# A change to a kernel

A Trainium2 kernel in Tile. Each change is traced through the code before it is run; then its result is given, and at the end why.

## The inputs

From the reference program:

~~~python
D_MODEL = 1024
BATCH = 1
SEQ = 512
DEPTH = 2
GRID_W = 64
CTX_LEN = 256
EPS = 1e-6
F32 = jnp.float32
MIX_WIDTH = D_MODEL
GROUP_W = MIX_WIDTH // 4
A_WIDTH = GROUP_W
A_HD = 64
A_HEADS = A_WIDTH // A_HD
MLP_CHUNK = 128
B_WIDTH = GROUP_W
B_HD = 64
B_HEADS = B_WIDTH // B_HD
GATE_RANK = 16
GATE_TEMP = 16.0
GLA_CHUNK = 64
C_WIDTH = GROUP_W
S5_IN = 16
S5_GROUPS = C_WIDTH // S5_IN
S5_STATE = 64
DT_MIN = 1e-3
DT_MAX = 1e-1
D_WIDTH = GROUP_W
MLA_HEADS = 4
MLA_NOPE = 64
MLA_ROPE = 32
MLA_V = D_WIDTH // MLA_HEADS
MLA_Q_RANK = 224
MLA_KV_RANK = 96
ROPE_BASE = 10000.0
Q_BLOCK = 128
D_FF = 2816
CONV_W = 3
A_COLS = 2 * A_WIDTH
B_COLS = 4 * B_WIDTH + 2 * GATE_RANK
C_COLS = C_WIDTH
D_COLS = MLA_Q_RANK + MLA_KV_RANK + MLA_ROPE
IN_COLS = A_COLS + B_COLS + C_COLS + D_COLS
SPLITS = (A_COLS, A_COLS + B_COLS, A_COLS + B_COLS + C_COLS)
kernel_name = "hybrid_headgroup_diffusion_block"
~~~

The reference program's inputs, by name, type and shape:

~~~text
x: float32 [1, 512, 1024]
c: float32 [1, 1024]
ctx: float32 [1, 256, 1024]
c_ctx: float32 [1024]
w_mod: float32 [2, 1024, 6144]
b_mod: float32 [2, 6144]
g_pre_mix: float32 [2, 1024]
g_post_mix: float32 [2, 1024]
g_pre_ffn: float32 [2, 1024]
g_post_ffn: float32 [2, 1024]
w_in: float32 [2, 1024, 2176]
sgu_norm: float32 [2, 4, 64]
sgu_w: float32 [2, 4, 128, 128]
sgu_b: float32 [2, 4, 128]
gla_w_gate: float32 [2, 2, 16, 256]
gla_b_gate: float32 [2, 2, 256]
gla_norm: float32 [2, 4, 64]
s5_a_re: float32 [2, 2, 16, 64]
s5_a_im: float32 [2, 2, 16, 64]
s5_log_dt: float32 [2, 2, 16]
s5_b_re: float32 [2, 2, 16, 64, 16]
s5_b_im: float32 [2, 2, 16, 64, 16]
s5_c_re: float32 [2, 2, 16, 16, 64]
s5_c_im: float32 [2, 2, 16, 16, 64]
s5_d: float32 [2, 16, 16]
s5_w_glu: float32 [2, 256, 256]
s5_b_glu: float32 [2, 256]
mla_q_norm: float32 [2, 224]
mla_w_uq: float32 [2, 224, 384]
mla_kv_norm: float32 [2, 96]
mla_w_ukv: float32 [2, 96, 512]
w_out: float32 [2, 1024, 1024]
ffn_w_up: float32 [2, 1024, 5632]
ffn_conv_w: float32 [2, 3, 5632]
ffn_conv_b: float32 [2, 5632]
ffn_w_down: float32 [2, 2816, 1024]
~~~

## The kernel

This version passes the check below. Parts that the changes do not touch are left out, as marked.

~~~python
from contextlib import nullcontext
from itertools import chain
from types import SimpleNamespace
import numpy as np
import concourse.bass as bass
import concourse.tile as tile
from concourse import mybir
F32 = mybir.dt.float32
F32R = mybir.dt.float32r
I32 = mybir.dt.int32
U8 = mybir.dt.uint8
AF = mybir.ActivationFunctionType
ALU = mybir.AluOpType
AX = mybir.AxisListType
PSUM = bass.MemoryType.PSUM
L = 2
D = 1024
NX, NCX = 512, 256
T = NX + NCX
KT = D // 128
FF = 2816
MFF = FF // 128
EPS = 1e-6
CHUNKS = [6, 6, 6, 4]
NCH = T // 8
KDVE = 5
PB = 3
XK, RK, KS = 4, 7, KT
AHD = 0
# ... lines 30 to 36 stand in the diff
    off, o = {}, 0
    for n, s in sizes:
        off[n] = (o, s)
        o += s
    return off, o
COLS, NCOLS = _offsets([
    ("bmod", 48), ("gpm", 8), ("gqm", 8), ("gpf", 8), ("gqf", 8),
    ("cw0", 44), ("cw1", 44), ("cw2", 44), ("cb", 44),
    ("bgate", 4), ("gnb", 2), ("gna", 2), ("bglu", 2), ("qn", 2), ("kvn", 1),
])
SM, NSM = _offsets([
    ("wsp", 512), ("bsp", 256), ("wuq", 1024), ("wukv", 512), ("wglu", 512), ("wg", 512),
    ("cx", 512), ("cy", 512), ("bre", 512), ("bim", 512), ("are", 32), ("aim", 32), ("ldt", 32),
    ("dd", 64),
])
CST, NCST = _offsets([("ident", 128), ("m2", 64), ("rope", 512), ("pk", 128)])
NC0 = 192
def w_units():
    u, o = {}, 0
    for n in WIN_U:
        c = 128 if n == "ck" else 256
        u["in", n] = (o, 8, c)
        o += 8 * c
    for j in range(4):
        u["out", j] = (o, 8, 256)
        o += 2048
    for m in range(MFF):
        u["up", m] = (o, 8, 256)
        o += 2048
    for c, n in enumerate(CHUNKS):
        for j in range(4):
            u["down", c, j] = (o, n, 256)
            o += n * 256
    return u, o
WU, NW = w_units()
TAG_BUFS = {"pg": 2, "pb2": 1, "pb1": 2, "px2": 1, "pc1": 2, "pd2": 1, "pe2": 2, "pd1": 2, "pf": 6, "pn": 2, "pn4": 1, "pm": 3}
class Net:
    def __init__(self, tc, a):
        self.tc, self.nc, self.a = tc, tc.nc, a
        self.uid = 0
        self.psd = {}
        self.gate = None
        self.uf = {}
    def pool(self, name, bufs=1, space=None, side=None):
        kw = {} if space is None else {"space": space}
        if side:
            kw["side"] = side
        return self.tc.tile_pool(name=name, bufs=bufs, reuse_waits="tile", **kw)
    def t(self, pool, shape, tag, dt=F32, bufs=None):
        self.uid += 1
        bufs = bufs or TAG_BUFS.get(tag)
        kw = {} if bufs is None else {"bufs": bufs}
        return pool.tile(list(shape), dt, tag=tag, name=f"{tag}_{self.uid}", **kw)
# ... lines 90 to 92 left out
    def load_sm(self, l, name, tile_ap, rows=(0, 128)):
        o, n = SM[name]
        self.nc.sync.dma_start(tile_ap, self.a["sm"][l, rows[0]:rows[1], o:o + n])
# ... lines 96 to 101 left out
    def rsqrt_dve(self, pool, src, n, scale, tag):
        stt, ts = self.nc.vector.scalar_tensor_tensor, self.nc.vector.tensor_scalar
        x, t, y = (self.t(pool, [128, n], tag + z) for z in "xty")
        yi = self.t(pool, [128, n], tag + "i", I32)
        ts(x[:], src, scale, EPS, op0=ALU.mult, op1=ALU.add)
        ts(yi[:], x[:].bitcast(I32), -0.5, 1597463007.0, op0=ALU.mult, op1=ALU.add)
        v = yi[:].bitcast(F32)
        for _ in range(3):
            stt(t[:], x[:], -0.5, v, op0=ALU.mult, op1=ALU.mult)
            self.nc.vector.tensor_tensor(t[:], t[:], v, op=ALU.mult)
            stt(y[:], t[:], 1.5, v, op0=ALU.add, op1=ALU.mult)
# ... lines 113 to 134 left out
    def load_w(self, l, key, i, n=1):
        o, nk, c = WU[key]
        w = nk * 128
        raw = self.t(self.wp, [128, 1024], "raw", bufs=4)
# ... lines 139 to 142 left out
        raw = self.load_w(l, key, i)
        return self.split(raw, raw.shape[1] * raw.shape[2], space)
    def h2_space(self):
        return [self.t(self.hp, [128, KT, 256], x, F32R)[:].rearrange("p k t -> p (k t)") for x in ("hh2", "hl2")]
    def split(self, src, n, space=None):
        nc = self.nc
        hi, lo = space or (self.t(self.wp, [128, 1024], x, F32R, bufs=3) for x in ("whi", "wlo"))
# ... lines 150 to 153 left out
        nc.vector.tensor_tensor(lv, src, hv.bitcast(F32), op=ALU.subtract)
# ... lines 155 to 174 left out
    def mod_tile(self, l, m, which=(0, 1), after=None, gate=None):
        raw = self.t(self.wp, [128, D], "rawm", bufs=2)
# ... lines 177 to 183 left out
    def mod_dot(self, l, wt, m, w):
        junk = self.t(self.wp, [128, D], "junk", mybir.dt.bfloat16, bufs=1)
        self.nc.vector.scalar_tensor_tensor(junk[:], wt, 1.0, self.silu[w][:], op0=ALU.mult, op1=ALU.mult,
                                            accum_out=self.modacc[l][:, w, m:m + 1])
    def mod_rows(self, pair, acc, k, halves):
        for q in range(4):
            self.nc.tensor.matmul(acc[32 * q:32 * q + 2, :], self.ct[:, k, :],
                                  halves[q // 2][:, q % 2 * 512:q % 2 * 512 + 512], start=k == 0, stop=k == KT - 1)
# ... lines 192 to 202 left out
    def mod_pair(self, pair, after):
        acc = self.t(self.psp, [128, 512], "pb1")
        self.nc.vector.memset(acc[:], 0.0)
        for k in range(KT):
            tiles = [self.t(self.cp, [128, D], f"silu{w}") if k % 2 == 0 else
                     self.t(self.wp, [128, D], "rawm", bufs=2) for w in range(2)]
# ... lines 209 to 212 left out
            yield
        row = self.t(self.wp, [128, 512], "junk", bufs=1)
# ... lines 215 to 217 left out
        yield
# ... lines 219 to 240 left out
    def square(self, pool, acc, v, x=""):
        sq = self.t(pool, [128, 2, 256], ("nsq" if acc else "nsa") + x, bufs=2 if acc and not x else 1)
# ... lines 243 to 247 left out
    def sums(self, pool, psp, ptag, width, pv, x="", acc=None):
        ps = self.t(psp, [128, width], ptag)
        if acc is None:
            for i in range(KT // 2):
# ... lines 252 to 264 left out
    def pool_copy(self, pool, pb, x=""):
        sb = self.t(pool, [128, 256], "npb" + x, bufs=1)
        self.nc.scalar.copy(sb[:], pb)
        return sb[:]
    def norms(self, l, part, g, yp, xp, pool, psp, store=None, pre=None):
        ps = self.sums(pool, psp, "pn", 512, yp, "o")
        yield
        pb = self.rstd(pool, ps, "o")
        yield
        acc = self.post_norm(l, part, g, yp, xp, pool, pb, pre)
        if store:
            store(g)
        if pre:
            ps = self.sums(pool, psp, "pn", 512, xp, acc=acc)
            yield
            pb = self.rstd(pool, ps)
            yield
            self.modulate(*pre, g, xp, pool, pb)
    def weave(self, script, units, chains):
        units = list(units)
        for s in script:
            if s != "u":
                next(chains[int(s)], None)
            elif units:
                units.pop(0)()
        for u in units:
            u()
        for c in chains:
            for _ in c:
                pass
    def modulate(self, l, part, g, pv, pool, pb, kdve=KDVE):
        nc = self.nc
        self.new_h(g)
        sb = self.pool_copy(pool, pb) if kdve < KT else None
        for k in KORDER:
            xk = pv(k // 2)[:, k % 2, :]
            u = self.t(pool, [128, 256], "nu", bufs=3)
            sh, sc = self.modc(l, part, k, g), self.modc(l, part + 1, k, g)
            hh, hl = self.hh[g][:, k, :], self.hl[g][:, k, :]
            if k >= kdve:
                w = self.t(pool, [128, 256], "nw", bufs=2)
                nc.gpsimd.tensor_tensor(u[:], xk, sb, op=ALU.mult)
                nc.scalar.activation(hh, u[:], AF.Identity, bias=sh, scale=sc)
                nc.scalar.activation(w[:], u[:], AF.Identity, bias=sh, scale=sc)
                nc.gpsimd.tensor_tensor(hl, w[:], hh.bitcast(F32), op=ALU.subtract)
            else:
                nc.vector.scalar_tensor_tensor(u[:], xk, sc, pb, op0=ALU.mult, op1=ALU.mult)
                nc.scalar.activation(hh, u[:], AF.Identity, bias=sh)
                self.hlast = nc.vector.scalar_tensor_tensor(hl, u[:], sh, hh.bitcast(F32), op0=ALU.add,
                                                            op1=ALU.subtract)
    def new_hx(self):
        self.hx = [self.t(self.hp, [128, 2, KT * 256], x, F32R) for x in ("hhx", "hlx")]
    def new_h(self, g):
        if g < 2:
            self.hh[g], self.hl[g] = (v[:, g].rearrange("p (k t) -> p k t", k=KT) for v in self.hx)
        else:
            self.hh[g] = self.t(self.hp, [128, KT, 256], f"hh{g}", F32R)
            self.hl[g] = self.t(self.hp, [128, KT, 256], f"hl{g}", F32R)
    def post_norm(self, l, part, g, yp, xp, pool, pb, squares):
        acc, seen = None, set()
        nc = self.nc
        sb = self.pool_copy(pool, pb, "o")
        for k in KORDER:
            yk, xk = yp(k // 2)[:, k % 2, :], xp(k // 2)[:, k % 2, :]
            u = self.t(pool, [128, 256], "nuo", bufs=2)
            gate = self.modc(l, part, k, g)
            if k >= KDVE:
                nc.gpsimd.tensor_tensor(u[:], yk, sb, op=ALU.mult)
                nc.scalar.activation(u[:], u[:], AF.Copy, scale=gate)
                nc.gpsimd.tensor_tensor(xk, xk, u[:], op=ALU.add)
            else:
                nc.vector.scalar_tensor_tensor(u[:], yk, gate, pb, op0=ALU.mult, op1=ALU.mult)
                nc.vector.tensor_tensor(xk, xk, u[:], op=ALU.add)
            seen.add(k)
# ... lines 339 to 361 stand in the diff
        n = 32
# ... lines 363 to 369 stand in the diff
            return small.setdefault(tag, early[:, len(small) * n:len(small) * n + n])
        are, aim, ldt = sm("are"), sm("aim"), sm("ldt")
        self.load_sm(l, "are", are[:])
# ... lines 373 to 382 stand in the diff
        for c in (6.28125, 1.93500518798828125e-3, 3.01991598100e-7):
            stt(zi[:], kk[:], -c, zi[:], op0=ALU.mult, op1=ALU.add)
        ts(zi[:], zi[:], 3.1415925, -3.1415925, op0=ALU.min, op1=ALU.max)
        nc.scalar.activation(cs[:], zi[:], AF.Abs)
# ... lines 387 to 393 stand in the diff
            return pw[:, ri, 1, 8 - j - m + 1:8 - j + 1, :]
        for d in range(2):
            dsl = slice(d * 16, (d + 1) * 16)
            nc.vector.memset(at(0, d, 0), 1.0)
            nc.vector.memset(at(1, d, 0), 0.0)
            tt(at(0, d, 1)[:, 0, :], mag[:, dsl], cs[:, dsl], op=ALU.mult)
# ... lines 400 to 418 stand in the diff
            ts(nr[:, dsl], at(0, d, 1)[:, 0, :], -1.0, None, op0=ALU.add)
            tt(t1[:, dsl], at(1, d, 1)[:, 0, :], aim[:, dsl], op=ALU.mult)
            tt(fr[:, dsl], nr[:, dsl], are[:, dsl], op=ALU.mult)
            tt(fr[:, dsl], fr[:, dsl], t1[:, dsl], op=ALU.add)
            tt(fi[:, dsl], at(1, d, 1)[:, 0, :], are[:, dsl], op=ALU.mult)
            tt(t1[:, dsl], nr[:, dsl], aim[:, dsl], op=ALU.mult)
            tt(fi[:, dsl], fi[:, dsl], t1[:, dsl], op=ALU.subtract)
        tt(dn[:], are[:], are[:], op=ALU.mult)
        tt(t1[:], aim[:], aim[:], op=ALU.mult)
        tt(dn[:], dn[:], t1[:], op=ALU.add)
        nc.vector.reciprocal(dn[:], dn[:])
        tt(fr[:], fr[:], dn[:], op=ALU.mult)
        tt(fi[:], fi[:], dn[:], op=ALU.mult)
        lo, hi = slice(0, 64), slice(64, 128)
        ev = self.s5d[l]
        def ld(nm, d, tag):
            dst = tl(tag, (128, 16, 16))
            o = SM[nm][0] + d * 256
            with self.behind(self.gate):
                nc.sync.dma_start(dst[:].rearrange("p a b -> p (a b)"), self.a["sm"][l, :, o:o + 256])
            return dst
        first = [ld(x, 1, y) for x, y in (("bre", "bx"), ("bim", "by"), ("cx", "cx"), ("cy", "cy"))]
        yield
        cp = self.t(p, [128, 4, 128], "es", bufs=1)[:, :2].rearrange("p r (m g) -> p r m g", m=8)
        for gh in range(2):
            ps_, gs = slice(gh * 64, gh * 64 + 64), slice(gh * 8, gh * 8 + 8)
            for d in range(2):
                jj = 8 if d == 0 else 0
# ... lines 447 to 462 stand in the diff
        for r in range(2):
            nc.vector.tensor_copy(lam[:, :, 0, r], cp[:, 0])
        nc.vector.tensor_copy(lam[:, :, 1, 0], cp[:, 1])
        ts(lam[:, :, 1, 1], cp[:, 1], -1.0, None, op0=ALU.mult)
        nc.sync.dma_start(self.s5d[l]["L"], lam.rearrange("p m j r c -> p (m j r c)"))
        diag = tl("dd", (128, 4, 16))
        self.load_sm(l, "dd", diag[:].rearrange("p a b -> p (a b)"))
        for d in (1, 0):
            ea, eb = (tl(x, (128, 9, 16)) for x in ("ea", "eb"))
            nc.vector.tensor_copy(ea[lo], pw[lo, 0, d])
            nc.vector.tensor_copy(ea[hi], pw[hi, 1, d])
            ts(eb[lo], pw[lo, 1, d], -1.0, None, op0=ALU.mult)
# ... lines 475 to 491 stand in the diff
            bb = tl("bb", (128, 16 * 16 + 16))
            nc.vector.memset(bb[:, 256:], 0.0)
            nc.vector.tensor_copy(bb[lo, :256], bbr[lo].rearrange("p a b -> p (a b)"))
            nc.vector.tensor_copy(bb[hi, :256], bbi[hi].rearrange("p a b -> p (a b)"))
            kp = None
            for g0 in range(0, 16, 4):
                yield
                if kp is None:
                    kp = self.t(psp, [128, 512], p1)
                gs = slice(g0, g0 + 4)
                sh = [128, 4, 9, 16]
                gt, g2 = four("gt"), four("gt2")
                def co(c):
                    return c[:, :, gs].rearrange("p j g -> p g j").unsqueeze(3).to_broadcast(sh)
                tt(gt, cx[:, gs, :].unsqueeze(2).to_broadcast(sh), co(ea), op=ALU.mult)
                tt(g2, cy[:, gs, :].unsqueeze(2).to_broadcast(sh), co(eb), op=ALU.mult)
                tt(gt, gt, g2, op=ALU.add)
                jo, ko = 1 - d, d
                nc.sync.dma_start(ev["G"][:, d, gs, :],
                                  gt[:, :, jo:jo + 8, :].rearrange("p g j o -> p g (j o)"))
                for q in range(4):
                    nc.tensor.matmul(kp[32 * q:32 * q + 32, g0 * 32:g0 * 32 + 128],
                                     bb[:, (g0 + q) * 16:(g0 + q) * 16 + 32],
                                     gt[:, q, ko:ko + 8, :].rearrange("p j o -> p (j o)"),
                                     start=True, stop=True)
                sh2 = [128, 4, 8, 16]
                et = self.t(p, sh2, "et", bufs=1)
                e2 = four("gt2", 8)
                def ce(c):
                    return c[:, d:d + 8, gs].rearrange("p j g -> p g j").unsqueeze(3).to_broadcast(sh2)
                tt(et[:], bbr[:, gs].unsqueeze(2).to_broadcast(sh2), ce(ea), op=ALU.mult)
                tt(e2, bbi[:, gs].unsqueeze(2).to_broadcast(sh2), ce(eb), op=ALU.mult)
                tt(et[:], et[:], e2, op=ALU.add)
                pe = self.t(psp, [128, 512], p1)
                for g in range(4):
                    nc.tensor.transpose(pe[:, g * 128:g * 128 + 128], et[:, g].rearrange("p s i -> p (s i)"), self.ident)
                es = self.t(p, [128, 4, 128], "es", bufs=1)
                nc.scalar.copy(es[:].rearrange("p g c -> p (g c)"), pe[:])
                nc.sync.dma_start(ev["E"][:, d, gs, :], es[:])
            nc.scalar.copy(ks[:].rearrange("p a b -> p (a b)"), kp[:])
            if d == 1:
                tt(diag[:], diag[:], ks[:, :, 112:128], op=ALU.add)
            else:
                tt(ks[:, :, 0:16], ks[:, :, 0:16], diag[:], op=ALU.add)
            o, n = ((112, 128), (0, 112))[d]
            for q in range(4):
                nc.sync.dma_start(ev["K"][q, :, :, o:o + n], ks[32 * q:32 * q + 16, :, :n])
    def mixer_c(self, l, uf, store, p, psp, p1, ctx_out):
        nc = self.nc
        tt = nc.vector.tensor_tensor
# ... lines 542 to 545 left out
        def load_e(d, gh):
            E = self.t(p, [128, 8, 128], "s5e", bufs=2)
            nc.sync.dma_start(E[:], ev["E"][:, d, gh * 8:gh * 8 + 8])
            return E
        def load_k(g0):
            TB = self.t(p, [128, 4, 128], "s5t", bufs=2)
# ... lines 552 to 639 left out
        for g0 in range(0, 16, 4):
            G = self.t(p, [128, 2, 4, 128], "s5e", bufs=2)
# ... lines 642 to 662 left out
        wg = self.t(p, [128, 2, 4, 128], "s5e", bufs=2)[:].rearrange("p a b c -> p (a b c)")[:, :512]
# ... lines 664 to 669 left out
        for m in range(2):
# ... lines 671 to 679 left out
            store(m, th)
    def mixer_b(self, l, e, gl, pg, psp, ctx_out):
        nc = self.nc
        tt, ts, stt = nc.vector.tensor_tensor, nc.vector.tensor_scalar, nc.vector.scalar_tensor_tensor
# ... lines 684 to 695 left out
        for hp in range(2):
            for h in (2 * hp, 2 * hp + 1):
# ... lines 698 to 703 left out
                ts(tmp[:, h % 2], ps[:, :T], b, 0.0, op0=ALU.add, op1=ALU.min)
# ... lines 705 to 707 left out
            for h in (2 * hp, 2 * hp + 1):
                ga, gm = gates[:, h], tmp[:, h % 2]
                tt(gm, gm, ga, op=ALU.subtract)
# ... lines 711 to 713 left out
                tt(gm[hi], gm[hi], ga[hi], op=ALU.subtract)
# ... lines 715 to 722 left out
        yield
        qd = e.q
        tmp = self.t(pg, [128, 2, T], "bsc")
        for h in range(4):
            nc.scalar.activation(tmp[:, h % 2, :tn], gates[:, h, :tn], AF.Exp, scale=1.0 / 16)
            stt(qd[:, h, :tn], qd[:, h, :tn], 0.125, tmp[:, h % 2, :tn], op0=ALU.mult, op1=ALU.mult)
        yield
# ... lines 730 to 757 left out
        for k in range(12):
# ... lines 759 to 775 left out
            sn = self.t(p, [128, 4, 64], "bst", bufs=2)
# ... lines 777 to 783 left out
        on = self.t(p, [128, 6, 4, 64], "bon")
# ... lines 785 to 802 left out
        rs = self.rsqrt_dve(p, ss[:, :4 * ni], 4 * ni, 1.0 / 64, "br")
        onv = on[:, :ni].rearrange("p i h v -> p (i h) v")
        tt(onv, onv, rs[:].unsqueeze(2).to_broadcast([128, 4 * ni, 64]), op=ALU.mult)
        yield
# ... lines 807 to 809 left out
        ts(hg[:], self.cols[l][:, o:o + 2], 0.5, None, op0=ALU.mult)
        for hp in range(2):
            th = self.t(pg, [128, 6, 4, 64], "bsc")[:].rearrange("p i h t -> p (i h t)")[:, :tn]
            nc.scalar.activation(th, rt[:, hp, :tn], AF.Tanh, scale=0.5)
            stt(rt[:, hp, :tn], th, 1.0, rt[:, hp, :tn], op0=ALU.add, op1=ALU.mult)
# ... lines 815 to 818 left out
            stt(rt[:, hp, :tn], ps[:, :tn], hg[:, hp:hp + 1], rt[:, hp, :tn], op0=ALU.mult, op1=ALU.mult)
    def mixer_a(self, l, ut, vt, wk, p, p2, ctx_out):
        nc = self.nc
        tt, stt = nc.vector.tensor_tensor, nc.vector.scalar_tensor_tensor
# ... lines 823 to 828 left out
        tm = wk[:, 768:]
        ss = self.t(p, [128, 24], "ass")
        for i in range(0, ni, 2):
            sq = tm[:, :512].rearrange("p (i c) -> p i c", i=2)
# ... lines 833 to 838 left out
        for hp in range(2):
# ... lines 840 to 845 left out
            stt(tm[:, :tn].rearrange("p (i t) -> p i t", t=128), ps[:, :tn].rearrange("p (i t) -> p i t", t=128), self.col(l, "gna", hp),
                bs[:, hp, :].unsqueeze(1).to_broadcast([128, ni, 128]), op0=ALU.mult, op1=ALU.add)
            tt(ut[:, hp, :tn], tm[:, :tn], ut[:, hp, :tn], op=ALU.mult)
    def h_slots(self, tag, dt=F32):
        v = self.t(self.hp, [128, 2, KT * 256], tag, F32R if dt == F32R else F32)
        return [v[:, j, :2 * T].rearrange("p (a t) -> p a t", a=2) for j in range(2)], v[:, 0, 2 * T:]
    def h2_slot(self, tag):
        v = self.t(self.hp, [128, KT, 256], tag, F32R)
# ... lines 854 to 859 left out
    def latent_norms(self, l, cq, ck, p, p2, p1, ctx_out):
        nc = self.nc
        ts, stt = nc.vector.tensor_scalar, nc.vector.scalar_tensor_tensor
# ... lines 863 to 876 left out
        ts(ms[:, :nq], ps[:, :nq], 1.0 / 224, None, op0=ALU.mult)
        stt(ms[:, :nq], ps[:, 12:12 + nq], 1.0 / 224, ms[:, :nq], op0=ALU.mult, op1=ALU.add)
        ts(ms[:, 6:12], ps[:, 6:12], 1.0 / 96, None, op0=ALU.mult)
        rs = self.rsqrt(p, ms[:], 12, 1.0, "dr")
        for which, srcs in ((1, [(ck, 96, "kvn", 0)]),
# ... lines 882 to 886 left out
            for src, rows, cn, cj in srcs:
                stt(src[:rows, :n], src[:rows, :n], self.col(l, cn, cj)[:rows], pb[:rows, :n],
                    op0=ALU.mult, op1=ALU.mult)
    def mixer_d(self, l, cq, ck, store, p, pg, ctx_out):
        nc = self.nc
        tt, ts, stt = nc.vector.tensor_tensor, nc.vector.tensor_scalar, nc.vector.scalar_tensor_tensor
# ... lines 893 to 927 left out
        def project(h):
# ... lines 929 to 935 left out
            tt(kl2[:64, hr], ps[:64, :T], kh2[:64, hr].bitcast(F32), op=ALU.subtract)
            if h < 2:
                nc.scalar.activation(kh2[r0, hr], kr[r0], AF.Copy)
                tt(kl2[r0, hr], kr[r0], kh2[r0, hr].bitcast(F32), op=ALU.subtract)
# ... lines 940 to 951 left out
            stt(ql2[:96, hr, :tn], f[:96, :tn], scale, qh2[:96, hr, :tn].bitcast(F32), op0=ALU.mult, op1=ALU.subtract)
        ot = {}
        def attend(h, qt):
# ... lines 955 to 961 left out
            for g in kg:
                gs = slice(g * 256, (g + 1) * 256)
                self.mm3(ps[:, g * 256 - k0:g * 256 - k0 + 256],
                         [((qh2[:96, hr, qs], ql2[:96, hr, qs]), (kh2[:96, hr, gs], kl2[:96, hr, gs]))])
            mx = self.t(p, [128, 3], "dmx", bufs=4)
            nc.vector.tensor_reduce(mx[:, 0:1], ps[:, :nk], axis=AX.X, op=ALU.max, negate=True)
            pr, pp = (self.t(self.pe, [128, T], x, bufs=PB)[:] for x in ("pr", "pt"))
# ... lines 969 to 983 left out
            return ts(ot[hp][:, qt, hr * 64:hr * 64 + 64], po, mx[:, 2:3], None, op0=ALU.mult)
# ... lines 985 to 987 left out
        def finish(hp):
# ... lines 989 to 991 left out
            for g in range(2):
                gs = slice(g * 256, g * 256 + 256)
                self.parts(g, slice(6 + hp, 7 + hp), ps[:, gs].unsqueeze(1))
            if ctx_out:
                mix = self.t(p, [128, T], "df")
                nc.scalar.copy(mix[:, NX:], ps[:, NX:T])
                store(hp, mix, NX)
        for h in range(2):
            project(h)
        yield
# ... lines 1002 to 1015 left out
    def parts(self, g, ks, src):
        self.nc.scalar.activation(self.hh[g][:, ks], src, AF.Copy)
        self.nc.vector.tensor_tensor(self.hl[g][:, ks], src, self.hh[g][:, ks].bitcast(F32), op=ALU.subtract)
# ... lines 1019 to 1029 left out
    def c_units(self, l, uf, psp, tag="pf", raw=None):
        wv = [None, None]
        def unit(half, g):
# ... lines 1033 to 1035 left out
            self.mm3(ps[:, :256], [((wv[half][0][:, k, :], wv[half][1][:, k, :]), self.hrhs(k, g)) for k in range(KT)])
# ... lines 1037 to 1039 left out
    def up_units(self, st, l, m, groups, psp):
        st.wv, st.px = [None, None], [None, None]
        def unit(half, g):
# ... lines 1043 to 1045 left out
            self.gemm_fm(st.wv[half], KT, self.hrhs, st.px[half], None, [g])
        return [lambda half=half, g=g: unit(half, g) for half in range(2) for g in groups]
    def ffn_up(self, l, m, groups, fp, psp, st=None):
# ... lines 1049 to 1055 left out
        for half in range(2):
# ... lines 1057 to 1060 left out
            self.gemm_fm(wv, KT, self.hrhs, px, pc, [g for g in groups if g not in done])
            zz.append(self.conv(l, m + half * MFF, px, pc, fp, f"z{half}"))
# ... lines 1063 to 1065 left out
        gt = self.t(fp, [128, 2, T], "g", F32R, bufs=8)
        nc.scalar.activation(gt[:, 0, :n], zg[:, :n], AF.Copy)
        nc.vector.tensor_tensor(gt[:, 1, :n], zg[:, :n], gt[:, 0, :n].bitcast(F32), op=ALU.subtract)
        return gt
    def down_units(self, l, c, gts, groups, y, psp, parts=None):
        nc = self.nc
        nk = CHUNKS[c]
        def unit(j, half):
# ... lines 1074 to 1085 left out
            for t0, tw, gg in segs:
                ps = self.t(psp, [128, 512], "pf")
                gs = slice(t0, t0 + tw)
                self.mm3(ps[:, :tw], [((wv[0][:, k, :], wv[1][:, k, :]), (gts[k][:, 0, gs], gts[k][:, 1, gs]))
# ... lines 1090 to 1095 left out
    def load_x(self, pool, src, n, bufs=8, js=range(4)):
        xs = []
        for j in js:
            x = self.t(pool, [128, 2, T], "g", bufs=bufs)
            self.nc.sync.dma_start(x[:, :, :n], src[:, 2 * j:2 * j + 2, :n])
            xs.append(x)
        return xs
    def xview(self, xs, g):
        return lambda i: xs[i][:, :, g * 256:g * 256 + 256]
    def run(self, out):
        from contextlib import ExitStack
        tc, nc, a = self.tc, self.nc, self.a
        es = ExitStack()
        cp = es.enter_context(self.pool("const"))
        self.wp = es.enter_context(self.pool("w"))
        self.hp = es.enter_context(self.pool("h"))
        dr = es.enter_context(tc.tile_pool(name="dram", bufs=1, space=bass.MemoryType.DRAM))
# ... lines 1113 to 1116 left out
        self.ct = self.t(cp, [128, KT, 2], "ct")
# ... lines 1118 to 1123 left out
        xd = self.t(dr, [128, KT, T], "dx")
        md = self.t(dr, [128, KT, T], "dmixr")
        psls, tabs = self.pool("psb", space=PSUM), self.pool("tab0", side="right")
        self.psp = psls.__enter__()
        tables = self.s5_tables(0, tabs.__enter__(), self.psp, "pb1")
        for _ in range(1 + TAB0):
            next(tables)
        with self.pool("start") as sp, self.pool("ps0", space=PSUM, side="right") as psp:
            ld = nc.sync.dma_start(self.ct[:], a["ct"])
            nc.scalar.activation(self.ct[:], self.ct[:], AF.Silu)
            xg = []
            def load_xg(g):
                x = self.t(sp, [128, KT, 256], "xg", bufs=3)
                xg.append(x)
                return nc.sync.dma_start(x[:], a["xt"][:, :, g * 256:g * 256 + 256])
            pm = self.t(psp, [128, 512], "pm")
            nc.vector.memset(pm[:], 0.0)
            self.gate = ld
            for k in range(KT):
                wm = self.t(sp, [128, 2 * D], "wm", bufs=4)
                with self.behind(self.gate):
                    self.gate = nc.sync.dma_start(wm[:], a["wmod0"][0, k])
                if k == XK:
                    with self.behind(self.gate):
                        self.gate = load_xg(0)
                if k == RK:
                    raw0 = [self.load_w(0, ("in", "c"), i) for i in range(2)]
                    self.gate = self.ld
                self.mod_rows(0, pm, k, (wm[:, :D], wm[:, D:]))
            with self.behind(self.gate):
                load_xg(1)
                self.gate = load_xg(2)
            def chain(g):
                ptag = (psp, "pn4", 512), (self.psp, "pb2", 1024)
                xv = lambda i: xg[g][:, 2 * i:2 * i + 2, :]
                ps = self.sums(sp, *ptag[g % 2], xv)
                yield
                pb = self.rstd(sp, ps, f=self.rsqrt_dve)
                yield
                self.modulate(0, 0, g, xv, sp, pb, KS)
            c = [chain(g) for g in range(3)]
            next(c[0])
            next(c[0])
            row = self.t(sp, [128, 512], "row")
            self.mod_columns(0, pm[:], row[:], self.t(psp, [128, 512], "pm"))
            self.mod_part(0, 1, bias=False)
            self.mod_part(0, 0, bias=False)
            uf = self.uf[0] = [self.t(self.wp, [128, D], "rawm", bufs=2)[:, :T] for _ in range(2)]
            units = self.c_units(0, uf, psp, "pm", raw0)
            self.weave("011uu12uu", units[0], c)
            self.weave("", units[1], [])
        xsrc = a["xt"]
        for l in range(L):
            ctx = l < L - 1
            G = (0, 1, 2) if ctx else (0, 1)
# ... lines 1179 to 1185 stand in the diff
                            m = 2 * j + half
                            wv = (self.split(self.pre.pop(0), 1024) if self.pre else
                                  self.wsplit(l, ("out", j), half))
                            for g in groups:
                                ps = self.t(psp, [128, 512], "pf")
                                self.mm3(ps[:, :256], [((wv[0][:, k, :], wv[1][:, k, :]), self.hrhs(k, g))
                                                       for k in range(KT)])
                                nc.scalar.copy(y[:, m, g * 256:g * 256 + 256], ps[:, :256])
                        return [lambda j=j, half=half: unit(j, half) for j in range(4) for half in range(2)]
                    def chain(g):
                        gs = slice(g * 256, g * 256 + 256)
# ... lines 1197 to 1203 stand in the diff
                    ups = [u for m in range(2) for u in self.up_units(up[m], l, m, up[0].done, psp)]
                    if ctx:
                        del ups[6:]
                    self.weave("", out_units((0,)), [])
                    with self.behind(self.ld):
                        xs = self.load_x(fp, xsrc, tn)
                    for g in G[2:]:
                        gs = slice(g * 256, g * 256 + 256)
                        self.new_h(g)
                        for k in range(0, KT, 2):
                            mt = self.t(fp, [128, T], f"z{k // 2 % 2}")[:, :512].rearrange("p (a t) -> p a t", a=2)
                            nc.sync.dma_start(mt, md[:, k:k + 2, gs])
                            self.parts(g, slice(k, k + 2), mt)
                    for g in G[1:]:
                        self.weave(WV[0], out_units((g,)), c[g - 1:g])
                    self.weave(WV[1] if ctx else WV[2], ups, c[-1:])
                with ExitStack() as ye:
                    te = ExitStack()
                    tables = iter(())
                    if ctx:
                        tables = self.s5_tables(1, te.enter_context(self.pool("tab1")), psp, "pn")
                    y = None
                    m = 0
                    pend = None
                    todo = []
                    if ctx:
                        self.silu_rows(psp)
                    for i in range(16) if ctx else ():
                        todo += [(l + 1, i, (0, 1)), (l + 1, 16 + 2 * i, (0,)), (l + 1, 17 + 2 * i, (0,))]
                    for c in range(4):
# ... lines 1234 to 1257 stand in the diff
                        xv = self.xview(xs, g)
# ... lines 1259 to 1265 stand in the diff
                    def parts(j):
                        if j not in kept:
                            kept[j] = self.split(self.load_w(l, ("down", pend[0], j), 0, 2), 1024,
                                                 self.h2_space() if j == 3 else None)
                        return kept[j]
                    down = [self.down_units(l, *pend, (g,), y, psp, parts) for g in G]
                    self.weave("", down[0], [])
                    if ctx:
                        uf = [self.t(self.wp, [128, D], "rawm", bufs=2)[:, :T] for _ in range(2)]
                        self.uf[l + 1] = uf
                        cu, late = self.c_units(l + 1, uf, psp)
                        self.weave(WV[4], down[1], c[:1])
                        self.weave(WV[5], down[2] + cu[:2], c[:2])
                        self.weave(WV[6], cu[2:], c[1:])
                        self.weave("", late, [])
                    else:
                        self.weave(WV[7], down[1], c)
            xsrc = xd
        es.close()
    def mixers(self, l, ctx, md, early=None):
        nc = self.nc
        G = (0, 1, 2) if ctx else (0, 1)
        G3 = (0, 1, 2)
        tn = T if ctx else NX
        mps = self.pool("mp")
        mp = mps.__enter__()
        cq = self.t(mp, [128, 2, T], "cq")
        ck = self.t(mp, [128, T], "ck")
        def fm(wv, groups):
            px = pc = None
            if 0 in groups:
                px = self.t(self.psg, [128, 512], "pg")
                self.gemm_fm(wv, KT, self.hrhs, px, None, [g for g in groups if g < 2])
            if 2 in groups:
                pc = self.t(self.psg, [128, 512], "pg")
                self.gemm_fm(wv, KT, self.hrhs, None, pc[:, :256], [2])
            return px, pc
        def half(n, i):
            return self.wsplit(l, ("in", n), i)
        def evac(dst, px, pc, rows=slice(0, 128), func=AF.Copy):
            nc.scalar.activation(dst[:, :NX], px[rows], func)
            if pc is not None:
                nc.scalar.activation(dst[:, NX:], pc[rows, :256], func)
        def tmajor(name, groups, sink):
            wvs = [half(name, q) for q in range(2)]
            for g in groups:
                ps = self.t(self.psg, [128, 512], "pg")
                for j in range(2):
                    js = slice(j * 128, j * 128 + 128)
                    self.mm3(ps[:, j * 256:j * 256 + 256],
                             [((self.hh[g][:, k, js], self.hl[g][:, k, js]),
                               (wvs[k // 4][0][:, k % 4, :], wvs[k // 4][1][:, k % 4, :])) for k in range(KT)])
                sink(g, ps)
        def store(o, k, mix, t0=0):
            nc.sync.dma_start(md[:, o + k, t0:tn], mix[:, t0:tn])
        psls, tabs, tables = early or (self.pool("psb", space=PSUM), None, None)
        if not early:
            self.psp = psls.__enter__()
        pcs = self.pool("pcp", space=PSUM, side="right")
# ... lines 1325 to 1339 left out
        def visit(n):
            for _ in range(n):
                next(rest, None)
        with self.pool("mc") as pm:
            with self.behind(self.hlast if tables else None):
                for _ in tables or ():
                    pass
            self.mixer_c(l, self.uf[l], lambda k, t: store(4, k, t), pm, pcp, "pc1", ctx)
# ... lines 1348 to 1363 left out
            for k in range(2):
                store(0, k, ut[:, k])
# ... lines 1366 to 1374 left out
            mgs = self.pool("mg", side="right")
            pg = mgs.__enter__()
            b = self.mixer_b(l, env, cq[:, 1], pg, ("pb2", "pb1"), ctx)
            next(b)
# ... lines 1379 to 1383 left out
            next(b)
# ... lines 1385 to 1388 left out
        with self.pool("mb") as env.p:
# ... lines 1390 to 1392 left out
            next(b)
# ... lines 1394 to 1396 left out
            next(b, None)
            for k in range(2):
                store(2, k, rt[:, k])
            psgs.__exit__(None, None, None)
            self.pe = None
            psds = self.pool("psd", space=PSUM, side="right")
            mds = self.pool("md", side="right")
            pd, psd = mds.__enter__(), psds.__enter__()
            self.psd = {2: [(psd, "pd2")], 1: [(psd, "pd1")]}
            d = self.mixer_d(l, cq, ck, lambda k, t, t0: store(6, k, t, t0), pd, pg, ctx)
            next(d)
        mxs.__exit__(None, None, None)
        psls.__exit__(None, None, None)
        with self.pool("pse", space=PSUM) as pse, self.pool("me") as self.pe:
            self.psd = {2: [(pse, "pe2"), (psd, "pd2"), (pse, "pe2")], 1: [(psd, "pd1")]}
            next(d, None)
# ... lines 1413 to 1422 left out
def lay_out(i):
# ... lines 1424 to 1433 left out
    out["xt"] = np.ascontiguousarray(xt.reshape(KT, 128, T).transpose(1, 0, 2))
    out["ct"] = np.ascontiguousarray(np.stack([f["c"][0], f["c_ctx"]]).reshape(2, KT, 128).transpose(2, 1, 0))
    out["wmod0"] = np.ascontiguousarray(f["w_mod"][0].reshape(KT, 128, 3, 2 * D).transpose(2, 0, 1, 3))
    out["wmod"] = np.ascontiguousarray(f["w_mod"].transpose(0, 2, 1).reshape(L, 48, 128, D))
    w = np.zeros((L, 128, NW), np.float32)
    sm = np.zeros((L, 128, NSM), np.float32)
# ... lines 1440 to 1446 left out
    for l in range(L):
# ... lines 1448 to 1476 left out
        def ps(name, v, r0=0):
            o, n = SM[name]
            v = np.asarray(v).reshape(v.shape[0], -1)
            sm[l, r0:r0 + v.shape[0], o:o + v.shape[1]] = v
# ... lines 1481 to 1494 left out
        ps("cx", dup(f["s5_c_re"][l].transpose(3, 0, 1, 2)))
        ps("cy", dup(f["s5_c_im"][l].transpose(3, 0, 1, 2)))
        ps("bre", dup(f["s5_b_re"][l].transpose(2, 0, 1, 3)))
        ps("bim", dup(f["s5_b_im"][l].transpose(2, 0, 1, 3)))
        ps("are", dup(f["s5_a_re"][l].transpose(2, 0, 1)))
        ps("aim", dup(f["s5_a_im"][l].transpose(2, 0, 1)))
        ps("ldt", np.broadcast_to(f["s5_log_dt"][l].reshape(1, 32), (128, 32)))
# ... lines 1502 to 1507 left out
    out["w"], out["sm"], out["cols"] = w, sm, cl
# ... lines 1509 to 1533 left out
def kernel(**inputs):
    import concourse.bacc as bacc
    from concourse.bass_utils import run_bass_kernel_spmd
# ... lines 1537 to 1540 left out
    out = nc.dram_tensor("out_0_dram", (128, KT, NX), F32, kind="ExternalOutput").ap()
# ... lines 1542 to 1546 left out
~~~

## The check

Each version is built for the chip and then run in the instruction-level simulator with its race detector on. The run must end, and the outputs must be finite and agree with the reference within bounds. A version can fail by a data race, a semaphore race, a deadlock, NaN or inf, wrong values, a read of memory that it has not written, or a refusal by the build. The simulator fills memory that was never written with NaN and refuses most reads of bytes that still belong to an earlier tile. Tile gives a tile its slot at its first write; tiles of one tag take their slots in the order in which the code first writes them, while other ready work may be reordered; a deadlock over slots is found when the kernel is built. The race detector takes semaphore waits and drains, with what follows from them, as order. Queue order serves between TensorE's matmuls and transposes, except in the row-tile case below; on another engine it does not order a compute instruction's write after an earlier compute instruction's read, whatever the distance. It also counts as data races, when nothing orders them, two engines on one PSUM bank and 32-partition quadrant, reads included; two matmuls from different row tiles of one tiling mode into one bank and quadrant; and two Pool instructions in which different Q7 cores both read or both write the same 16 partitions, the cores being counted from each operand's start partition. A wait on an engine's compute instruction covers its earlier compute instructions. Most reads of SBUF or PSUM bytes last written under another tensor's name are refused, padding included.

## Change 1, to the kernel above

~~~diff
--- before.py
+++ after.py
@@ -30,7 +30,7 @@
 AHO = 0
 WV = ["uu0u0u00u0", "0u0u0u0u", "0u0u0u0u", "", "0uu0u0uu0u0", "1u0u1u0u1uu1u", "0101u0u0u0", "0u0u0u0u"]
 KORDER = [0, 5, 1, 2, 6, 3, 4, 7]
-TAB0 = 2
+TAB0, TAB1 = 2, 2
 TMAJOR = ("va", "vb")
 WIN_U = ["cq", "q", "k", "vb", "r", "c", "ck", "ua", "va"]
 def _offsets(sizes):
@@ -339,23 +339,23 @@
             if squares and k ^ 1 in seen:
                 acc = self.square(pool, acc, xp(k // 2))
         return acc
-    def exact_exp(self, p, out, x, n):
+    def exact_exp(self, p, out, x, n, work):
         nc = self.nc
         k = self.t(p, [128, n], "ek")
         r = self.t(p, [128, n], "er")
-        q = self.t(p, [128, n], "eq")
-        ki = self.t(p, [128, n], "eki", I32)
+        q, ki = (v[:] for v in work)
+        ki = ki.bitcast(I32)
         ts, stt = nc.vector.tensor_scalar, nc.vector.scalar_tensor_tensor
         ts(r[:], x, -87.0, 88.0, op0=ALU.max, op1=ALU.min)
         ts(k[:], r[:], 1.4426950408889634, 12582912.0, op0=ALU.mult, op1=ALU.add)
         ts(k[:], k[:], -12582912.0, None, op0=ALU.add)
         stt(r[:], k[:], -0.693359375, r[:], op0=ALU.mult, op1=ALU.add)
         stt(r[:], k[:], 2.12194440e-4, r[:], op0=ALU.mult, op1=ALU.add)
-        ts(q[:], r[:], 1.0 / 5040, None, op0=ALU.mult)
+        ts(q, r[:], 1.0 / 5040, None, op0=ALU.mult)
         for c in (1.0 / 720, 1.0 / 120, 1.0 / 24, 1.0 / 6, 0.5, 1.0):
-            stt(q[:], q[:], c, r[:], op0=ALU.add, op1=ALU.mult)
-        ts(ki[:], k[:], 127.0, 8388608.0, op0=ALU.add, op1=ALU.mult)
-        stt(out, q[:], 1.0, ki[:].bitcast(F32), op0=ALU.add, op1=ALU.mult)
+            stt(q, q, c, r[:], op0=ALU.add, op1=ALU.mult)
+        ts(ki, k[:], 127.0, 8388608.0, op0=ALU.add, op1=ALU.mult)
+        stt(out, q, 1.0, ki.bitcast(F32), op0=ALU.add, op1=ALU.mult)
     def s5_tables(self, l, p, psp, p1):
         nc, tc = self.nc, self.tc
         tt, ts, stt = nc.vector.tensor_tensor, nc.vector.tensor_scalar, nc.vector.scalar_tensor_tensor
@@ -363,7 +363,7 @@
         def tl(tag, shape=(128, n)):
             return self.t(p, shape, tag)
         def four(tag, j=9):
-            return self.t(p, [128, 4, 9, 16], tag, bufs=2 if tag == "gt" else 1)[:, :, :j]
+            return self.t(p, [128, 4, 9, 16], tag, bufs=2 if tag == "gt" and l == 0 else 1)[:, :, :j]
         early = tl("ks", (128, 4, 128))[:].rearrange("p a b -> p (a b)")
         small = {}
         def sm(tag):
@@ -373,10 +373,13 @@
         self.load_sm(l, "aim", aim[:])
         self.load_sm(l, "ldt", ldt[:])
         dt, mag, zr, zi = sm("dt"), sm("mag"), sm("zr"), sm("zi")
-        self.exact_exp(p, dt[:], ldt[:], n)
+        work = sm("eq"), sm("eki")
+        self.exact_exp(p, dt[:], ldt[:], n, work)
         tt(zr[:], are[:], dt[:], op=ALU.mult)
         tt(zi[:], aim[:], dt[:], op=ALU.mult)
-        self.exact_exp(p, mag[:], zr[:], n)
+        self.exact_exp(p, mag[:], zr[:], n, work)
+        if l:
+            yield
         kk, sn, cs = sm("kk"), sm("sn"), sm("cs")
         ts(kk[:], zi[:], 0.15915494309189535, 12582912.0, op0=ALU.mult, op1=ALU.add)
         ts(kk[:], kk[:], -12582912.0, None, op0=ALU.add)
@@ -387,7 +390,10 @@
         ts(cs[:], cs[:], -1.0, 1.5707963267948966, op0=ALU.mult, op1=ALU.add)
         nc.scalar.activation(sn[:], zi[:], AF.Sin)
         nc.scalar.activation(cs[:], cs[:], AF.Sin)
+        if l:
+            yield
         pw = tl("pw", (128, 2, 2, 9, 16))
+        ptmp = early[:, 14 * n:].rearrange("p (m g) -> p m g", g=16)
         def at(ri, d, j, m=1):
             if d == 0:
                 return pw[:, ri, 0, j:j + m, :]
@@ -400,19 +406,21 @@
             tt(at(1, d, 1)[:, 0, :], mag[:, dsl], sn[:, dsl], op=ALU.mult)
             m = 1
             while m < 8:
-                tm = tl("ptmp", (128, m, 16))
+                tm = ptmp[:, :m]
                 br = at(0, d, m).to_broadcast([128, m, 16])
                 bi = at(1, d, m).to_broadcast([128, m, 16])
                 sr, si = at(0, d, 1, m), at(1, d, 1, m)
                 qr, qi = at(0, d, m + 1, m), at(1, d, m + 1, m)
                 tt(qr, sr, br, op=ALU.mult)
-                tt(tm[:], si, bi, op=ALU.mult)
-                tt(qr, qr, tm[:], op=ALU.subtract)
+                tt(tm, si, bi, op=ALU.mult)
+                tt(qr, qr, tm, op=ALU.subtract)
                 tt(qi, sr, bi, op=ALU.mult)
-                tt(tm[:], si, br, op=ALU.mult)
-                tt(qi, qi, tm[:], op=ALU.add)
+                tt(tm, si, br, op=ALU.mult)
+                tt(qi, qi, tm, op=ALU.add)
                 m *= 2
-        fr, fi, dn, t1 = tl("ek"), tl("er"), tl("eq"), sm("kk")
+        if l:
+            yield
+        fr, fi, dn, t1 = tl("ek"), tl("er"), sm("eq"), sm("kk")
         nr = sm("zr")
         for d in range(2):
             dsl = slice(d * 16, (d + 1) * 16)
@@ -447,16 +455,16 @@
                 nc.vector.tensor_copy(cp[ps_, :, 0, d * 8:d * 8 + 8], pw[ps_, :, d, jj, gs])
         m = 1
         while m < 8:
-            tm = tl("ptmp", (128, m, 16))
+            tm = ptmp[:, :m]
             br, bi = (cp[:, ri, m - 1:m, :].to_broadcast([128, m, 16]) for ri in range(2))
             sr, si = cp[:, 0, :m], cp[:, 1, :m]
             qr, qi = cp[:, 0, m:2 * m], cp[:, 1, m:2 * m]
             tt(qr, sr, br, op=ALU.mult)
-            tt(tm[:], si, bi, op=ALU.mult)
-            tt(qr, qr, tm[:], op=ALU.subtract)
+            tt(tm, si, bi, op=ALU.mult)
+            tt(qr, qr, tm, op=ALU.subtract)
             tt(qi, sr, bi, op=ALU.mult)
-            tt(tm[:], si, br, op=ALU.mult)
-            tt(qi, qi, tm[:], op=ALU.add)
+            tt(tm, si, br, op=ALU.mult)
+            tt(qi, qi, tm, op=ALU.add)
             m *= 2
         lam = tl("ks", (128, 4, 128))[:].rearrange("p a b -> p (a b)").rearrange(
             "p (m j r c) -> p m j r c", m=8, j=2, r=2)
@@ -475,17 +483,18 @@
             nc.vector.tensor_copy(eb[hi], pw[hi, 0, d])
             bre, bim, cx, cy = first if d else [ld(x, 0, y) for x, y in (
                 ("bre", "bx"), ("bim", "by"), ("cx", "cx"), ("cy", "cy"))]
-            bbr, bbi = (tl(x, (128, 16, 16)) for x in ("bbr", "bbi"))
+            bbw = four("gt").rearrange("p a b c -> p (a b c)")
+            bbr, bbi = (bbw[:, o:o + 256].rearrange("p (a b) -> p a b", b=16) for o in (0, 256))
             frb = fr[:, d * 16:d * 16 + 16].unsqueeze(2).to_broadcast([128, 16, 16])
             fib = fi[:, d * 16:d * 16 + 16].unsqueeze(2).to_broadcast([128, 16, 16])
             b1 = self.t(p, [128, 4, 9, 16], "gt2", bufs=1)[:].rearrange("p a b c -> p (a b c)")[:, :256].rearrange(
                 "p (a b) -> p a b", b=16)
-            tt(bbr[:], bre[:], frb, op=ALU.mult)
+            tt(bbr, bre[:], frb, op=ALU.mult)
             tt(b1, bim[:], fib, op=ALU.mult)
-            tt(bbr[:], bbr[:], b1, op=ALU.subtract)
-            tt(bbi[:], bre[:], fib, op=ALU.mult)
+            tt(bbr, bbr, b1, op=ALU.subtract)
+            tt(bbi, bre[:], fib, op=ALU.mult)
             tt(b1, bim[:], frb, op=ALU.mult)
-            tt(bbi[:], bbi[:], b1, op=ALU.add)
+            tt(bbi, bbi, b1, op=ALU.add)
             ts(cx[hi], cx[hi], -1.0, None, op0=ALU.mult)
             ts(cy[hi], cy[hi], -1.0, None, op0=ALU.mult)
             ks = tl("ks", (128, 4, 128))
@@ -1179,7 +1188,7 @@
             tn = T if ctx else NX
             self.mixers(l, ctx, md, (psls, tabs, tables) if l == 0 else None)
             with self.pool("f") as fp, self.pool("psf", space=PSUM) as psp:
-                with self.pool("y1") as yp:
+                with self.pool("n1") as np_, self.pool("y1") as yp:
                     y = self.t(yp, [128, KT, T], "y")
                     def out_units(groups):
                         def unit(j, half):
@@ -1197,7 +1206,7 @@
                         def store(g):
                             for j in range(4):
                                 nc.sync.dma_start(xd[:, 2 * j:2 * j + 2, gs], xs[j][:, :, gs])
-                        yield from self.norms(l, 2, g, lambda i: y[:, 2 * i:2 * i + 2, gs], self.xview(xs, g), fp,
+                        yield from self.norms(l, 2, g, lambda i: y[:, 2 * i:2 * i + 2, gs], self.xview(xs, g), np_,
                                               psp, store, (l, 3))
                     c = [chain(g) for g in G]
                     up = [SimpleNamespace(done=(0, 1) if ctx else (0,)) for _ in range(2)]
@@ -1234,24 +1243,24 @@
                         gts = []
                         for i in range(CHUNKS[c]):
                             gts.append(self.ffn_up(l, m, G, fp, psp, up[m] if m < 2 else None))
-                            if c == 0:
-                                for _ in range(2):
-                                    next(tables, None)
-                            for _ in range(1 if c == 0 else -(-len(todo) // (20 - m)) if m < 20 else len(todo)):
+                            if m >= TAB1:
+                                next(tables, None)
+                            for _ in range(1 if m < 13 else -(-len(todo) // (20 - m)) if m < 20 else len(todo)):
                                 if todo:
                                     self.mod_tile(*todo.pop(0), after=self.last)
                             m += 1
                             if i == 0 and pend:
                                 if y is None:
-                                    for _ in tables:
-                                        pass
-                                    te.close()
-                                    y = self.t(ye.enter_context(self.pool("y2")), [128, KT, T], "y")
+                                    y = self.t(ye.enter_context(self.pool("y2", side="right")), [128, KT, T], "y")
                                 self.weave("", self.down_units(l, *pend, G, y, psp), [])
                         pend = (c, gts)
                     if ctx:
                         for p in range(6):
                             self.mod_part(l + 1, p, which=(0, 1) if p < 2 else (0,))
+                    for _ in tables:
+                        pass
+                    te.close()
+                    np_ = ye.enter_context(self.pool("n2"))
                     xs = self.load_x(fp, xd, tn)
                     def chain(g):
                         gs = slice(g * 256, g * 256 + 256)
@@ -1259,7 +1268,7 @@
                         def store(g):
                             for j in range(4):
                                 nc.sync.dma_start((xd if ctx else out)[:, 2 * j:2 * j + 2, gs], xs[j][:, :, gs])
-                        return self.norms(l, 5, g, lambda i: y[:, 2 * i:2 * i + 2, gs], xv, fp, psp, store,
+                        return self.norms(l, 5, g, lambda i: y[:, 2 * i:2 * i + 2, gs], xv, np_, psp, store,
                                           (l + 1, 0) if ctx else None)
                     c = [chain(g) for g in G]
                     kept = {}
~~~

### Trace

Step 1, the hunks in order.
- TAB0, TAB1 = 2, 2: TAB1 is new.
- exact_exp: q and ki come from a `work` pair instead of tags "eq" and "eki".
- four: tag "gt" has bufs 2 only for l == 0, otherwise 1.
- s5_tables: work = sm("eq"), sm("eki"); three extra yields for l = 1; ptmp is a view of `early` from column 14*n.
- Power loop and cp loop: tm becomes ptmp[:, :m]; dn becomes sm("eq").
- bbr and bbi: the two tiles become halves of one `four("gt")` tile.
- run: pool n1 around y1; norms take np_ in place of fp.
- FFN loop: one next(tables) for each m >= TAB1; mod_tile pacing changes; y2 moves to side right; tables are drained and te closed after the loop; pool n2 opens then.

Step 2, exact_exp. Is work legal and written? `q, ki = (v[:] for v in work)` gives two [128, 32] views. q is first written by `ts(q, r[:], 1.0 / 5040, ...)` and ki by `ts(ki, k[:], 127.0, 8388608.0, ...)`, both before the stt that reads them. Element size is 4 on both sides of each bitcast. The second call overwrites the pair only after the first call's `stt(out, q, ...)`, and the overlap within `early` is tracked by Tile. This is sound.

Step 3, do the small slots meet ptmp? The order is are, aim, ldt, dt, mag, zr, zi, eq, eki, kk, sn, cs: 12 slots, columns 0 to 383. ptmp starts at 14*32 = 448 and has 64 columns, which is m = 4 by g = 16. The loops use m = 1, 2, 4, so ptmp[:, :4] fits exactly. sm("eq"), sm("kk") and sm("zr") later return existing entries. Disjoint.

Step 4, is `early` alive for the last use of ptmp? It holds the "ks" slot, with pool bufs 1. The next tile of the tag is `lam = tl("ks", ...)`, created after the cp loop. That loop ends with `tt(qi, qi, tm, op=ALU.add)` at m = 4. After it no code names early, dn, t1 or nr; fr and fi are tiles "ek" and "er". lam can take the slot.

Step 5, bbr and bbi. `bbw = four("gt").rearrange(...)` covers 4*9*16 = 576 columns; bbr is 0:256, bbi is 256:512. Both are fully written by `tt(bbr, bre[:], frb, ...)` and `tt(bbi, bre[:], fib, ...)` before being read. b1 uses tag "gt2", a separate slot. Contents are correct. What remains is how long bbw lives, since it shares tag "gt" with the tile made in the g0 loop.

Step 6, layer 0, bufs 2. At d = 1 bbw takes one slot. At g0 = 0 gt takes the other. At g0 = 4 a third tile of the tag is needed; gt of g0 = 0 is finished once its adds, its DMA to ev["G"] and its four matmuls are done, so that slot returns to the free pool while bbw stays. The same holds at g0 = 8 and 12. At d = 0 the new bbw takes whichever slot is free. With slots taken from a free pool, layer 0 moves on, with gt effectively single-buffered.

Step 7, layer 1, bufs 1. The call is `self.s5_tables(1, te.enter_context(self.pool("tab1")), psp, "pn")`, so l is 1 and `bufs=2 if tag == "gt" and l == 0 else 1` gives 1. At d = 1 bbw occupies the only slot. Its readers are the copies into bb and, inside the g0 loop, `tt(et[:], bbr[:, gs]...)` and `tt(e2, bbi[:, gs]...)` for g0 = 0, 4, 8 and 12. At g0 = 0 the code does `gt, g2 = four("gt"), four("gt2")` and first writes gt with `tt(gt, cx[:, gs, :]..., co(ea), op=ALU.mult)`. That write needs the slot of bbw, so it needs all four trips' readers of bbw to finish.

Step 8, can the scheduler run those readers early? The et product at g0 = 0 reads only bbr and ea, so it might be moved up. The other reader writes e2 = four("gt2", 8), whose tag has bufs 1. The previous tile of that tag is g2, whose reader is `tt(gt, gt, g2, op=ALU.add)`. This add cannot run until gt has been written. First writes within a tag keep code order, so e2 cannot pass g2. The chain is gt(g0=0) waits for bbw's release; the release waits for tt(e2, bbi); e2 waits for g2's release; g2's release waits for the add on gt. It closes on itself. Trips g0 = 4, 8 and 12 add more readers of bbw behind the same cycle.

Step 9, does anything escape it? Does the layer 1 generator get that far? There are three added yields, one after `first`, then one per g0. next(tables) is called from m = 2 up to 21, 20 times, and `for _ in tables: pass` drains the rest before te.close(). So the code is traced in full and the cycle is in the instruction list. In the old code bbr and bbi had tags of their own, so no such link existed.

Step 10, the added yields. Between them DVE and ScalarE work of ffn_up is traced; the state in `early`, "ek" and "er" belongs to pool tab1, and nobody else uses those tags there. Nothing breaks here.

Step 11, pools. n1 is opened before y1 and closed after it; its user is the norms chain drained by weave. The second chain reads np_ after it is rebound to n2, and the first set of generators is exhausted by then. tab1 is on the left above f, y2 is on the right, te closes before n2 opens, and ye unwinds n2 then y2. The order is stack-like. The space total cannot be formed, since many tiles stand in lines left out.

Step 12, mod_tile pacing. todo has 48 entries. m = 0..12 take 13, leaving 35; at m = 13 the share is ceil(35/7) = 5, and from there five per trip empties it by m = 19. All are traced before mod_part.

Step 13, PSUM. In layer 1 kp is held in "pn" over the g0 loop and pe takes the second of 2 buffers; the printed FFN trips take down units from "pf". silu_rows is left out.

Step 14, weighing. Steps 7 and 8 give a slot cycle that holds on every schedule and is met when the kernel is built. Space is the only rival that could come earlier, and no printed sum points to it. The forecast is that the build finds a deadlock on tag "gt" in the layer 1 tables.

Verdict before the run: it deadlocks (chance of passing: 3 in 100).

### Result

The version deadlocked.

~~~text
DeadlockException: Deadlock detected!
Tile bb_1063_7352 (needed by I-7353, InstMemset from kernel.py::502) is waiting for a slot of tag 'bb' of pool 'tab1' (bufs=1); all of that tag's slots are held by bb_929_6312.
Tile cx_1058_7337 (needed by I-7338, InstDMACopy from kernel.py::446) is waiting for a slot of tag 'cx' of pool 'tab1' (bufs=1); all of that tag's slots are held by cx_905_6126.
Tile cy_1059_7339 (needed by I-7340, InstDMACopy from kernel.py::446) is waiting for a slot of tag 'cy' of pool 'tab1' (bufs=1); all of that tag's slots are held by cy_906_6128.
Tile gt_987_6825 (needed by I-6827, InstTensorTensor from kernel.py::515) is waiting for a slot of tag 'gt' of pool 'tab1' (bufs=1); all of that tag's slots are held by gt_926_6301.
Tile gt2_990_6836 (needed by I-6838, InstTensorTensor from kernel.py::532) is waiting for a slot of tag 'gt2' of pool 'tab1' (bufs=1); all of that tag's slots are held by gt2_988_6826.
Tile et_1009_6992 (needed by I-6994, InstTensorTensor from kernel.py::531) is waiting for a slot of tag 'et' of pool 'tab1' (bufs=1); all of that tag's slots are held by et_989_6835.
Tile ea_1054_7327 (needed by I-7329, InstTensorCopy from kernel.py::480) is waiting for a slot of tag 'ea' of pool 'tab1' (bufs=1); all of that tag's slots are held by ea_924_6295.
Tile eb_1055_7328 (needed by I-7331, InstTensorScalarPtr from kernel.py::482) is waiting for a slot of tag 'eb' of pool 'tab1' (bufs=1); all of that tag's slots are held by eb_925_6296.
Tile whi_1602_11121 (needed by I-11123, InstActivation from kernel.py::153) is waiting for a slot of tag 'whi' of pool 'w' (bufs=3); all of that tag's slots are held by whi_1486_10376, whi_1490_10408, whi_1598_11089.
Tile raw_1621_11330 (needed by I-11331, InstDMACopy from kernel.py::140) is waiting for a slot of tag 'raw' of pool 'w' (bufs=4); all of that tag's slots are held by raw_1601_11119, raw_1605_11151, raw_1608_11157, raw_1617_11298.
[cut]
~~~

## Trying a fix

Steps 7 and 8 found it: gt_926, holding bbr and bbi, keeps the single slot from gt_987 (line 515). gt2_990 (line 532), which carries a read of bbi, waits for gt2_988, whose add needs gt_987. The message is cut. bbw must leave tag "gt"; "ks" is idle then.

~~~diff
--- before.py
+++ after.py
@@ -484,5 +484,5 @@
             bre, bim, cx, cy = first if d else [ld(x, 0, y) for x, y in (
                 ("bre", "bx"), ("bim", "by"), ("cx", "cx"), ("cy", "cy"))]
-            bbw = four("gt").rearrange("p a b c -> p (a b c)")
+            bbw = tl("ks", (128, 4, 128))[:].rearrange("p a b -> p (a b)")
             bbr, bbi = (bbw[:, o:o + 256].rearrange("p (a b) -> p a b", b=16) for o in (0, 256))
             frb = fr[:, d * 16:d * 16 + 16].unsqueeze(2).to_broadcast([128, 16, 16])
~~~

The 512 columns fit a "ks" tile exactly, so the pool gains no byte. lam leaves the slot after its DMA; ks is first written after the g0 loop, behind every reader of bbw. At d = 0 bbw waits only for the K DMAs of d = 1. The add on gt then frees gt2, and one gt buffer suffices. Remaining risk: a hidden fault in the longer life of tab1, the pool total or left-out lines. Chance of passing: 82 in 100.

The patched version passed the check.

The run confirms that the cycle is gone and that no second fault stops the check; the patched version was not run on a chip. The patch cures the fault and keeps the space saving. It gives up overlap between the directions: at d = 0 `bbw` waits for the K DMAs, but not "only" for them, as `tt(diag[:], diag[:], ks[:, :, 112:128], op=ALU.add)` also reads ks. Nor does the cycle alone show that `bbw` "must" leave the tag for "ks" in particular: giving `bbr` and `bbi` tags of their own again would break the cycle too, but here the space that the change saved is needed while `tab1` and `y2` are open together.

## Why change 1 failed

The first write of a tile of a one-slot tag waits for every access of its predecessor, so if one of those accesses depends on that write, neither can ever run. The rule follows from slots being given at the first write and released only after every access of the tile, and from first writes within a tag keeping code order.

Before the change, `bbr` and `bbi` had tags of their own and `gt` had two slots in both layers, so the loop's first write never waited for their readers.

On a chip. The build stops while the instructions are being ordered, so no program exists and nothing reaches a chip.

The trace in hindsight. Steps 7 and 8 decided it and hold. Recounted: 12 small slots end at column 383, ptmp fills 448 to 511, there are 20 calls of `next(tables)`, and todo has 48 entries with 35 left at m = 13.

Step 6 rested on a guess about how free slots are taken. The failing run's list is cut and supports it only weakly, and the patched version no longer puts bbw in tag "gt", so its pass does not test it. Steps 11 and 13 left space and silu_rows open; the pass shows that neither stops the patched version, whose pools need the same space.

To carry over. When a long-lived tile is moved onto a tag that later code also allocates, count the tiles of that tag that are alive at once against its slots. Where they do not fit, check every access to the tile whose slot is waited for: none may need, for example through data or through a slot of another tag, what the waiting tile must produce.
